# A change to a kernel

A Trainium2 kernel in raw Bass. Each change is traced through the code before it is run; then its result is given, and at the end why.

## The inputs

From the reference program:

~~~python
D_MODEL = 1024
BATCH = 1
SEQ = 512
DEPTH = 1
CHUNK = 64
MEM_LEN = 256
MIX_DIM = D_MODEL
GLA_HEADS = 4
GLA_DV = MIX_DIM // 2 // GLA_HEADS
GLA_DK = GLA_DV // 2
GLA_GATE_RANK = 16
GLA_TAU = 16.0
SB_HEADS = 8
SB_HD = MIX_DIM // 2 // SB_HEADS
SB_BLOCK = 128
MEM_HEADS = 4
MEM_HD = D_MODEL // MEM_HEADS
N_EXPERTS = 32
TOP_K = 4
D_EXPERT = D_MODEL
SWIGLU_LIMIT = 7.0
SWIGLU_ALPHA = 1.702
EXPERT_BLOCK = 128
EPS = 1e-5
Q_G = GLA_HEADS * GLA_DK
V_G = GLA_HEADS * GLA_DV
SB_W = SB_HEADS * SB_HD
IN_SPLITS = (Q_G, Q_G, V_G, GLA_GATE_RANK, V_G, SB_W, SB_W, SB_W)
IN_DIM = sum(IN_SPLITS)
IN_OFFSETS = tuple(int(v) for v in np.cumsum(IN_SPLITS)[:-1])
kernel_name = "hybrid_gla_stickbreak_moe_block"
_drawn_inputs = setup_inputs
def setup_inputs(seed: int = 0) -> dict:
    key = jax.random.key(seed)
    ks = jax.random.split(key, 24)
    def nrm(k, shape, scale):
        return jax.random.normal(k, shape, jnp.float32) * scale
    def gain(k, shape):
        return 1.0 + 0.05 * jax.random.normal(k, shape, jnp.float32)
    L = DEPTH
    return {
        'x': nrm(ks[0], (BATCH, SEQ, D_MODEL), 1.0),
        'mem': nrm(ks[1], (BATCH, MEM_LEN, D_MODEL), 1.0),
        'g_mix': gain(ks[2], (L, D_MODEL)),
        'w_in': nrm(ks[3], (L, D_MODEL, IN_DIM), D_MODEL ** -0.5),
        'w_gla_gate': nrm(ks[4], (L, GLA_GATE_RANK, Q_G), GLA_GATE_RANK ** -0.5),
        'b_gla_gate': nrm(ks[5], (L, Q_G), 0.5),
        'g_gla_head': gain(ks[6], (L, GLA_DV)),
        'w_out': nrm(ks[7], (L, MIX_DIM, D_MODEL), MIX_DIM ** -0.5),
        'g_mem_q': gain(ks[8], (L, D_MODEL)),
        'g_mem_kv': gain(ks[9], (L, D_MODEL)),
        'w_mq': nrm(ks[10], (L, D_MODEL, MEM_HEADS * MEM_HD), D_MODEL ** -0.5),
        'w_mk': nrm(ks[11], (L, D_MODEL, MEM_HEADS * MEM_HD), D_MODEL ** -0.5),
        'w_mv': nrm(ks[12], (L, D_MODEL, MEM_HEADS * MEM_HD), D_MODEL ** -0.5),
        'w_mo': nrm(ks[13], (L, MEM_HEADS * MEM_HD, D_MODEL), (MEM_HEADS * MEM_HD) ** -0.5),
        'g_ffn': gain(ks[14], (L, D_MODEL)),
        'w_router': nrm(ks[15], (L, D_MODEL, N_EXPERTS), D_MODEL ** -0.5),
        'b_router': nrm(ks[16], (L, N_EXPERTS), 0.01),
        'w_gu': nrm(ks[17], (L, N_EXPERTS, D_MODEL, 2 * D_EXPERT), D_MODEL ** -0.5),
        'b_gu': nrm(ks[18], (L, N_EXPERTS, 2 * D_EXPERT), 0.02),
        'w_down': nrm(ks[19], (L, N_EXPERTS, D_EXPERT, D_MODEL), D_EXPERT ** -0.5),
        'b_down': nrm(ks[20], (L, N_EXPERTS, D_MODEL), 0.02),
        'g_final': gain(ks[21], (D_MODEL,)),
    }
def setup_inputs(seed=0):
    import zlib
    import numpy as np
    out = dict(_drawn_inputs(seed))
    spreads = {}
    factors = {'b_gu': 5.846, 'b_down': 6.682}
    for name, (base, spread) in spreads.items():
        noise = np.random.default_rng([zlib.crc32(name.encode()), seed]).standard_normal(out[name].shape)
        drawn = base * np.exp(spread * noise) if base else spread * noise
        out[name] = __import__('jax').numpy.asarray(drawn.astype(out[name].dtype))
    for name, factor in factors.items():
        out[name] = (out[name] * factor).astype(out[name].dtype)
    return out
~~~

## The kernel

This version passes the check below. Parts that the changes do not touch are left out, as marked.

~~~python
from contextlib import ExitStack
import numpy as np
import concourse.bass as bass
from concourse import mybir
F32 = mybir.dt.float32
F32R = mybir.dt.float32r
I32 = mybir.dt.int32
U32 = mybir.dt.uint32
ALU = mybir.AluOpType
ACT = mybir.ActivationFunctionType
AX = mybir.AxisListType
P = 128
T = 512
TT = T // P
D = 1024
KT = D // P
M = 256
MT_ = M // P
# ... lines 19 to 23 left out
MEM_HEADS = 4
# ... lines 25 to 44 left out
        self.names, self.bank, self.taker, self.before = [], {}, {}, {}
        self.last, self.next = {}, 0
    def add(self, name, taker, pool=tuple(range(8))):
        b = pool[self.next % len(pool)]
        self.next += 1
        self.before[name] = self.last.get(b)
        self.last[b] = name
        self.names.append(name)
        self.bank[name], self.taker[name] = b, taker
# ... lines 54 to 74 left out
ATTEND = [("pT", 0), ("pT", 1), ("oc", 0), ("pT", 2), ("pT", 3), ("oc", 1), ("oc", 2), ("oc", 3)]
LAST_ORDER = [(0, 0), (1, 0), (0, 1), (1, 1), (2, 0), (2, 1), (3, 0), (3, 1)]
FINAL = [(0, 0, D), (1, 0, D), (2, 0, D), (3, 0, 512), (3, 512, D)]
def plan_banks():
    plan = Banks()
    for j in range(4):
        plan.add(("qs", j), "dve")
    for j in range(4):
        plan.add(("ks", j), "dve")
    for i in range(TT):
        plan.add(("vs", i), "act" if i % 2 else "dve", pool=(6, 7))
    for p in range(PAIRS):
        for part in (0, 1):
            for g in (BETWEEN if 2 * p + part == 5 else []) + FILL[2 * p + part]:
                plan.add(g, "act" if g in ACT_FILL else "dve", pool=(6, 7))
        plan.add(("av", p), "dve", pool=(6, 7))
    for f in range(4):
        plan.add(("gT", f), "dve", pool=(6, 7))
    for i in range(TT):
        plan.add(("y1", i, 0), "dve", pool=tuple(range(4)))
    for kk in range(4):
        plan.add(("mT", kk), "dve")
# ... lines 97 to 116 stand in the diff
            if part[0] == "h3":
                for u in range(2):
                    plan.add(("h3", part[1], u), "act" if u or part[1] == 3 else "dve", pool=most)
            elif part[0] != "tb":
                plan.add(part, "dve", pool=most)
    plan.add(("table",), "dve", pool=(7,))
    plan.add(("count",), "dve", pool=(1,))
    plan.add(("tgate",), "dve", pool=(6,))
    plan.add(("gatesT",), "dve", pool=(7,))
    return plan
SB_SEG = [(0, 0, 0), (1, 0, 512), (2, 0, 896), (2, 256, 1152)]
SB_COLS = 1280
def build(nc, x, mem, g_mix, w_in, w_gla_gate, b_gla_gate, g_gla_head, w_out, g_mem_q, g_mem_kv,
          w_mq, w_mk, w_mv, w_mo, g_ffn, w_router, b_router, w_gu, b_gu, w_down, b_down, g_final,
          x_t, w_q, gain_cols, b_gu_t, out):
    plan = plan_banks()
    rows_dram = nc.dram_tensor("rows_scratch", [T, D], F32).ap()
    acc_dram = nc.dram_tensor("acc_scratch", [T + PADS, D], F32).ap()
    with ExitStack() as ctx:
        def sb(name, shape, dt=F32):
            return ctx.enter_context(nc.sbuf_tensor(name, shape, dt))
        def sem(name):
            return ctx.enter_context(nc.semaphore(name))
        ring = sb("ring", [P, 6, 4096])
        scratch = ring[:, 4:6, :].rearrange("p a b -> p (a b)")
# ... lines 142 to 147 stand in the diff
        mix_at = nc.sbuf_base
        MIX = sb("MIX", [P, KT, T])
        v_at = nc.sbuf_base
        VSb = sb("VSb", [P, 2048])
        vg_at = nc.sbuf_base
        VGb = sb("VGb", [P, 2048])
        RGb = sb("RGb", [P, 2048])
        STb = sb("STb", [P, 2048])
        q_at = nc.sbuf_base
        QGb = sb("QGb", [P, 1024])
        KDb = sb("KDb", [P, 1024])
        tab_at = nc.sbuf_base
        w_glr_r = sb("w_glr_split", [P, KT, 32], F32R)
        ident = sb("ident", [P, P])
        tri_at = nc.sbuf_base
# ... lines 163 to 165 left out
        before = sb("before", [P, P])
# ... lines 167 to 176 left out
        xn = A[:, :].rearrange("p (i d) -> p i d", i=TT)
        xT = A[:, :].rearrange("p (k t) -> p k t", k=KT)
        rstd_row = STb[:, 0:T]
        w_glr = MIX[:, 5, 0:KT * 16].rearrange("p (k c) -> p k c", k=KT)
        qsT = A[:, 0:2048].rearrange("p (j t) -> p j t", j=4)
        ksT = A[:, 2048:4096].rearrange("p (j t) -> p j t", j=4)
        vs = VSb[:, :].rearrange("p (i c) -> p i c", i=TT)
        sb_w = [scratch[:, 2560 * b:2560 * b + SB_COLS] for b in range(2)]
        sb_sp = [scratch[:, 2560 * b + SB_COLS:2560 * b + 2 * SB_COLS] for b in range(2)]
        kg = scratch[:, 5120:5120 + 1024].rearrange("p (i c) -> p i c", i=TT)
        log_a = scratch[:, 6208:6208 + 1024].rearrange("p (i c) -> p i c", i=TT)
        silu_t = [scratch[:, a:a + 512] for a in (7232, 5120)]
        glrT = KDb[0:33, 0:512]
        kd = KDb[:, :].rearrange("p (i c) -> p i c", i=TT)
        vg = VGb[:, :].rearrange("p (i c) -> p i c", i=TT)
        og = VGb[:, :].rearrange("p (i h d) -> p i h d", i=TT, h=4)
        rg = RGb[:, :].rearrange("p (i c) -> p i c", i=TT)
        qg = QGb[:, :].rearrange("p (j t) -> p j t", j=2)
        state = STb[:, :].rearrange("p (c j d) -> p c j d", c=N_CHUNKS, j=2)
# ... lines 196 to 206 stand in the diff
        logits = QGb[:, 320:448].rearrange("p (i e) -> p i e", i=TT)
        top_v = QGb[:, 448:480].rearrange("p (i k) -> p i k", i=TT)
        top_i = QGb[:, 480:512].rearrange("p (i k) -> p i k", i=TT)
# ... lines 210 to 223 left out
        h3T = [RGb[:, 1024 * b:1024 * b + 1024].rearrange("p (k t) -> p k t", k=KT) for b in range(2)]
        pick_rhs = STb[:, 0:16 * 3 * E].rearrange("p (n c) -> p n c", n=16)
        onehot = pick_rhs[:, :, 0:E]
        in_slot = [a[:, 384 * b:384 * b + K * C].rearrange("p (n c) -> p n c", n=K)
                   for a in (VSb, RGb) for b in range(2)]
# ... lines 229 to 254 left out
        oh_over = RGb[:, 1536:2048].rearrange("p (n e) -> p n e", n=16)
        over_slot = RGb[:, 0:16 * C].rearrange("p (n c) -> p n c", n=16)
        acc_f = KDb[0:C, COLS:2 * COLS]
        extra_row = KDb[0:C - CS, 2 * COLS:3 * COLS].bitcast(I32)
        src_row = KDb[0:C, 3 * COLS:4 * COLS].bitcast(I32)
        item_expert = KDb[:, 320:320 + MAX_ITEMS].bitcast(I32)
        item_col = KDb[:, 384:384 + MAX_ITEMS].bitcast(I32)
        pairs_less_1_i = KDb[:, 448:449].bitcast(I32)
        gather_idx = KDb[0:C, 449:450].bitcast(I32)
        scatter_idx = KDb[0:C - CS, 450:451].bitcast(I32)
        col_row = [KDb[:, 600 + 4 * n:604 + 4 * n] for n in range(2)]
        gate_col, tok_col, extra_gate = [[a[:, n:n + 1] for a in col_row] for n in range(3)]
        bias_col = [KDb[:, 456 + 16 * n:472 + 16 * n] for n in range(2)]
        iota_c = KDb[:, 488:488 + C]
        bonus = KDb[:, 568:600]
# ... lines 270 to 274 left out
        over_rhs = fl[:, 2 * KT * CP:2 * KT * CP + 16 * 3 * MORE].rearrange("p (n c) -> p n c", n=16)
        gl_rows = [A[:, 0:1536], VGb[:, 0:1536]]
        gate_t = [A[:, 1536:2304], RGb[:, 0:768]]
        lin_t = [A[:, 2304:3072], RGb[:, 768:1536]]
        sig_t = [A[:, 3072:3840], STb[:, 0:768]]
        iota_tok = VGb[:, 1536:2048]
        no_sums = VGb[:, 0:D]
        sums_at_end = [gu_half for s in (4, 5) for gu_half in (ring[:, s, 0:D], ring[:, s, 2 * D:3 * D])]
        bias_gates = STb[:, 1536:2048]
        bias_rhs = H[:, 6:8, :].rearrange("p a b -> p (a b)")
        ring_r = nc.alloc_sbuf_tensor_at("ring_split", [P, 6, 4096], F32R, offset=ring_at)
        scratch_r = ring_r[:, 4:6, :].rearrange("p a b -> p (a b)")
        sb_hi = [scratch_r[:, 2560 * b:2560 * b + SB_COLS] for b in range(2)]
        sb_lo = [scratch_r[:, 2560 * b + SB_COLS:2560 * b + 2 * SB_COLS] for b in range(2)]
        neg_tri_r = nc.alloc_sbuf_tensor_at("neg_tri_r", [P, P], F32R, offset=tri_at)
        neg_ones_r = nc.alloc_sbuf_tensor_at("neg_ones_r", [P, P], F32R, offset=tri_at + P * 4)
        H_hi = nc.alloc_sbuf_tensor_at("H_hi", [P, KT, T], F32R, offset=h_at)
        H_lo = nc.alloc_sbuf_tensor_at("H_lo", [P, KT, T], F32R, offset=x_at)
# ... lines 293 to 298 stand in the diff
                                for name, at in (("y_hi", v_at), ("y_lo", v_at + 4096),
                                                 ("slot_tok", mix_at + 4 * 1536))]
        psum = ctx.enter_context(nc.psum_tensor("psum", [P, 8, 512], F32))
        def bank(name):
            return psum[:, plan.bank[name], :]
# ... lines 304 to 328 left out
        s_full = sem("psum_bank_filled")
        s_act_took = sem("bank_emptied_by_act")
# ... lines 331 to 348 left out
        s_kd = sem("decayed_keys_ready")
        s_rgexp = sem("silu_exp_ready")
        s_rgd = sem("silu_gate_ready")
# ... lines 352 to 357 stand in the diff
        s_accinit = sem("extra_sums_zeroed")
        s_zero = sem("zero_rows_built")
        s_x2b = sem("residual_with_bias_ready")
# ... lines 361 to 413 left out
        def wait_filled(eng, name):
            eng.wait_ge(s_full, plan.filled(name))
        def wait_emptied(eng, name):
            eng.wait_ge(s_act_took if plan.taker[name] == "act" else s_dve_took, plan.emptied(name))
# ... lines 418 to 484 left out
        def _(sp):
            for part in range(4):
                ks = slice(2 * part, 2 * part + 2)
                sp.dma_start(xT[:, ks, :], x_t[:, ks, :]).then_inc(s_xT[part], 16)
                sp.dma_start(slot(0)[:, ks, :], w_q[:, ks, :]).then_inc(s_q[part] if part < 3 else s_w[0], 16)
            for n, (s, src, after) in enumerate(LOADS):
# ... lines 491 to 498 left out
                if n == 1:
                    for u in range(2):
                        ks = slice(4 * u, 4 * u + 4)
                        sp.dma_start(slot(s)[:, ks, :], src[:, ks, :]).then_inc(s_w[s] if u else s_khalf, 16)
# ... lines 503 to 518 left out
            for i in range(TT):
                sp.dma_start(acc_dram[i * P:(i + 1) * P, :], no_sums).then_inc(s_accinit, 16)
# ... lines 521 to 534 left out
            sp.dma_start(g_fin, g_final.rearrange("(a d) -> a d", a=1).broadcast_to([P, D])).then_inc(s_gfin, 16)
# ... lines 536 to 568 left out
        def _(pe):
            mm = nc.tensor.matmul
# ... lines 571 to 611 left out
            for part in range(4):
                ks = (2 * part, 2 * part + 1)
# ... lines 614 to 808 left out
            for kk in range(4):
                b = begin(("mT", kk))
                for u in range(2):
                    for mi in range(MT_):
# ... lines 813 to 821 left out
            for c in range(4):
                name = ("mk0", "mk1")[c // 2]
                wait_split(name)
                b = begin(("km", c))
# ... lines 826 to 831 left out
            for mi in range(MT_):
                for half in range(2):
                    name = ("mv0", "mv1")[half]
                    wait_split(name)
                    b = begin(("vm", mi, half))
# ... lines 837 to 839 left out
            for j in range(8):
                name = ("mq0", "mq1")[j // 4]
                wait_split(name)
                b = begin(("qm", j))
# ... lines 844 to 862 stand in the diff
                    for mt in range(MT_):
                        b = begin(("pT", h, mt))
                        for i in range(TT):
                            last = nc.tensor.transpose(b[:, i * P:(i + 1) * P],
# ... lines 867 to 880 stand in the diff
                    mm(psum[:, 2, 0:P], lhsT=ones[:, :], rhs=ident[:, :], start=True, stop=True)
            def route_transpose(i):
                pe.wait_ge(s_res, TT + i + 1)
# ... lines 884 to 889 left out
            def route_logits(i):
# ... lines 891 to 893 left out
                for u in range(2):
                    wait_emptied(pe, ("h3", i, u))
                    for k in range(4 * u, 4 * u + 4):
                        last = mm(b[:, 0:E], lhsT=h3T[i % 2][:, k, :], rhs=w_rt[:, k, :], start=k == 0,
                                  stop=k == KT - 1)
                done(last)
            def route_ranks(i):
                b = begin(("rk", i))
                if i > 0:
                    pe.wait_ge(s_upto, i)
                    mm(b[:, 0:E], lhsT=ones[:, :], rhs=picks_upto[:, i - 1, :], start=True, stop=False)
# ... lines 905 to 908 left out
                done(mm(b[:, 0:E], lhsT=before[:, :], rhs=picks[:, i, :], start=i == 0, stop=True))
            def route_table(i):
# ... lines 911 to 914 left out
                for k in range(K):
                    last = mm(b[0:C, 0:2 * E], lhsT=in_slot[i][:, k, :], rhs=pick_rhs[:, K * i + k, 0:2 * E],
# ... lines 917 to 919 left out
            def route_gates():
                b = begin(("tgate",))
                for i in range(TT):
# ... lines 923 to 925 left out
                    for k in range(K):
                        last = mm(b[0:C, 0:E], lhsT=in_slot[i][:, k, :], rhs=pick_rhs[:, K * i + k, 2 * E:3 * E],
# ... lines 928 to 1165 left out
        def _(act):
# ... lines 1167 to 1170 left out
            def took(name, ins):
                assert plan.taker[name] == "act"
                ch_took[0] += 1
                assert plan.emptied(name) == ch_took[0], name
                ins.then_inc(s_act_took, 1)
# ... lines 1176 to 1179 left out
            def norm_rows(base, col):
                for i in range(TT):
# ... lines 1182 to 1184 left out
                    go(xn[:, i, :], X[:, i, :], ACT.Copy,
                       scale=rstd[:, col + i:col + i + 1]).then_inc(s_xn, 1)
# ... lines 1187 to 1189 left out
            def split_hi(name, u):
# ... lines 1191 to 1194 left out
                go(chunk_part(name, 0)[:, 4 * u:4 * u + 4, :], slot(s)[:, 4 * u:4 * u + 4, :],
                   ACT.Copy).then_inc(s_chi, 1)
# ... lines 1197 to 1200 left out
            for part in range(4):
                act.wait_ge(s_xT[part], 16)
                for k in (2 * part, 2 * part + 1):
                    go(H_hi[:, k, :], xT[:, k, :], ACT.Copy, scale=gcols[:, k:k + 1]).then_inc(s_ahi, 1)
                wait_q(act, part)
                ks = slice(2 * part, 2 * part + 2)
# ... lines 1207 to 1214 left out
            power_half(rstd[:, 0:TT], ssq[:, 0:TT], D).then_inc(s_r0, 1)
            act.wait_ge(s_small, 64)
            go(w_glr_r[:, :, 0:16], w_glr[:, :, :], ACT.Copy).then_inc(s_ahi, 1)
# ... lines 1218 to 1224 left out
            def gate_log():
# ... lines 1226 to 1228 left out
                go(KDb[:, :], KDb[:, :], ACT.Ln, bias=one_col[:, :]).then_inc(s_gzln, 1)
# ... lines 1230 to 1239 left out
            def rg_sigmoid(i):
# ... lines 1241 to 1248 left out
                go(t, t, ACT.Exp, scale=-1.0).then_inc(s_rgexp, 1)
            def og_rstd(tp):
# ... lines 1251 to 1260 left out
                go(rstd[:, cs], rstd[:, cs], ACT.Exp, scale=-0.5).then_inc(s_ogr, 1)
            def gT_hi(f):
                wait_filled(act, ("gT", f))
                go(H_hi[:, f, :], bank(("gT", f)), ACT.Copy, scale=gcols[:, 4 * KT:4 * KT + 1]).then_inc(s_ahi, 1)
# ... lines 1265 to 1273 left out
            def sb_split_hi(h):
                act.wait_ge(s_sbspm, h + 1)
                go(sb_hi[h % 2], sb_sp[h % 2], ACT.Copy).then_inc(s_sbhi, 1)
# ... lines 1277 to 1283 left out
            def mix_hi(f):
                wait_filled(act, ("rg", 3))
                wait_emptied(act, ("av", f - 4))
                go(H_hi[:, f, :], MIX[:, f, :], ACT.Copy).then_inc(s_ahi, 1)
# ... lines 1288 to 1326 left out
            for mi in range(MT_):
                ch.link(go(mem_junk, mem_rows[:, mi, :], ACT.Square, accum_out=ssq[:, 12 + mi:13 + mi]))
            ch.link(power_half(rstd[:, 12:14], ssq[:, 12:14], D))
            for mi in range(MT_):
                ins = go(mem_rows[:, mi, :], mem_rows[:, mi, :], ACT.Copy, scale=rstd[:, 12 + mi:13 + mi])
                if mi == 0:
                    ch.inc(ins)
            ins.then_inc(s_memn, 1)
            def res1(i):
# ... lines 1336 to 1343 stand in the diff
            for k in range(KT):
                wait_filled(act, ("mT", k // 2))
                go(mT_hi[:, k, :], bank(("mT", k // 2))[:, (k % 2) * 256:(k % 2) * 256 + 256], ACT.Copy,
                   scale=gcols[:, 2 * KT + k:2 * KT + k + 1]).then_inc(s_ahi, 1)
# ... lines 1348 to 1355 stand in the diff
                wait_filled(act, ("vm", mi, 1))
                took(("vm", mi, 1), go(vm[:, mi, 512:1024], bank(("vm", mi, 1)), ACT.Copy))
            wait_filled(act, ("mT", 3))
            for k in range(KT):
                wait_filled(act, ("h2T", k))
                go(H_hi[:, k, :], bank(("h2T", k)), ACT.Copy, scale=gcols[:, KT + k:KT + k + 1])\
                    .then_inc(s_ahi, 1)
# ... lines 1363 to 1371 stand in the diff
                for i in range(TT):
                    act.wait_ge(s_smax, TT * hp + i + 1)
                    b = bank(("sc", i, hp))
                    for u in range(2):
                        h = 2 * hp + u
                        c = 4 * i + h
                        ins = go(probs[:, i, h, :], b[:, u * 256:(u + 1) * 256], ACT.Exp,
                                 bias=neg_max[:, c:c + 1], accum_out=row_sum[:, c:c + 1])
                        if u == 0:
                            ch.inc(ins)
# ... lines 1382 to 1389 stand in the diff
                for dt in range(2):
                    wait_filled(act, ("oc", h, dt))
                    go(H_hi[:, 2 * h + dt, :], bank(("oc", h, dt)), ACT.Copy).then_inc(s_ahi, 1)
            def rstd_3(i):
                act.wait_ge(s_res, TT + i + 1)
                ch.link(go(xn[:, i, :], X[:, i, :], ACT.Square, accum_out=ssq[:, 8 + i:9 + i]))
                power_half(rstd[:, 8 + i:9 + i], ssq[:, 8 + i:9 + i], D).then_inc(s_r3, 1)
            def rows_3(i):
                act.wait_ge(s_r3, i + 1)
                go(xn[:, i, :], X[:, i, :], ACT.Copy, scale=rstd[:, 8 + i:9 + i]).then_inc(s_xn, 1)
            def h3_out(i, u=1):
# ... lines 1401 to 1403 left out
                took(("h3", i, u), go(h3T[i % 2][:, 4 * u:4 * u + 4, :].rearrange("p k t -> p (k t)"),
                                      bank(("h3", i, u)), ACT.Copy))
# ... lines 1406 to 1428 left out
            def rows_copy(t, b, big):
                act.wait_ge(s_gused, 4 * t + 4)
                ins = go(gl_rows[b][:, 0:1024].rearrange("p (a b) -> p a b", a=2), psum[:, BANK[b]:BANK[b] + 2, :], ACT.Copy)
                if big:
                    ins = go(gl_rows[b][:, 1024:1536], psum[:, BANK[b] + 2, :], ACT.Copy)
                ins.then_inc(s_srow, 1)
            def sigmoid(t, b, big):
                act.wait_ge(s_sgmin, t + 1)
                n = KT * (CP if big else CS)
                go(sig_t[b][:, 0:n], gate_t[b][:, 0:n], ACT.Sigmoid, scale=ALPHA).then_inc(s_ssig, 1)
# ... lines 1439 to 1466 left out
            for half in range(2):
                at = slice((1 - half) * CS, (2 - half) * CS)
                go(y_hi[at, half, :], psum[at, 2, :], ACT.Copy, scale=gate_col[1][at, :]).then_inc(s_yhi, 1)
            nc.scalar.preload_act_table_set("natural_log_exp_and_others")
            for i in range(TT):
                act.wait_ge(s_xfin, (3, 4, 6, 8)[i])
                ch.link(go(xn[:, i, :], X[:, i, :], ACT.Square, accum_out=ssq[:, i:i + 1]))
                power_half(rstd[:, i:i + 1], ssq[:, i:i + 1], D).then_inc(s_fss, 1)
        @block.vector
        def _(dve):
# ... lines 1477 to 1479 left out
            def took(name, ins):
                assert plan.taker[name] == "dve"
                n_took[0] += 1
                assert plan.emptied(name) == n_took[0], name
                ins.then_inc(s_dve_took, 1)
            def copy_out(name, dst, scale=None):
                wait_filled(dve, name)
                if scale is None:
                    took(name, v.tensor_copy(dst, bank(name)))
                else:
                    took(name, v.tensor_scalar(dst, bank(name), scale, None, ALU.mult))
            def split_lo(name, u):
# ... lines 1492 to 1494 left out
                ks = slice(4 * u, 4 * u + 4)
# ... lines 1496 to 1498 left out
            def split_chunk_lo(name):
                split_lo(name, 0)
                split_lo(name, 1)
# ... lines 1502 to 1505 left out
            for part in range(4):
                ks = slice(2 * part, 2 * part + 2)
# ... lines 1508 to 1517 left out
            v.tensor_copy(rstd_row, bank(("ks", 3))).then_inc(s_rrow, 1)
# ... lines 1519 to 1526 left out
            v.tensor_tensor(w_glr_r[:, :, 16:32], w_glr[:, :, :], w_glr_r[:, :, 0:16].bitcast(F32),
                            ALU.subtract).then_inc(s_alo, 1)
# ... lines 1529 to 1545 left out
            def gla_gate(tp):
                dve.wait_ge(s_ogr, tp + 1)
                dve.wait_ge(s_rgd, 2 * tp + 2)
                for i in (2 * tp, 2 * tp + 1):
                    for h in range(4):
                        c = 16 + 4 * i + h
                        ins = v.scalar_tensor_tensor(og[:, i, h, :], og[:, i, h, :], rstd[:, c:c + 1],
# ... lines 1553 to 1556 left out
            def decay_keys():
                for j in range(2):
                    wait_emptied(dve, ("gs", j))
                for i in range(2):
                    ins = v.tensor_tensor(kd[:, 2 * i:2 * i + 2, :], kd[:, 2 * i:2 * i + 2, :],
# ... lines 1562 to 1565 left out
            def rg_gate(i):
                dve.wait_ge(s_rgexp, i + 1)
                v.tensor_tensor(rg[:, i, :], rg[:, i, :], silu_t[i % 2], ALU.mult).then_inc(s_rgd, 1)
            def fill(g):
# ... lines 1570 to 1595 left out
                elif kind == "U":
                    u = g[1]
                    prev = ("U", u - 1)
                    for step in range(4):
# ... lines 1600 to 1604 left out
                        else:
                            for j in range(2):
                                ins = v.scalar_tensor_tensor(
# ... lines 1608 to 1622 left out
            def log_decay():
                la = log_a.rearrange("p i c -> p (i c)")
                dve.wait_ge(s_gzln, 1)
                v.scalar_tensor_tensor(la, la, 0.0, KDb[:, :], ALU.min, ALU.subtract).then_inc(s_loga, 1)
            def mix_lo(f):
                dve.wait_ge(s_ahi, hi_count(("mix", f)))
                v.tensor_tensor(MIX_lo[:, f, :], MIX[:, f, :], H_hi[:, f, :].bitcast(F32),
                                ALU.subtract).then_inc(s_alo, 1)
# ... lines 1631 to 1661 left out
            split_chunk_lo("rg")
# ... lines 1663 to 1698 left out
            split_chunk_lo("out1")
            def add_residual(stage, i, half):
# ... lines 1701 to 1703 left out
                took((stage, i, half), v.tensor_tensor(X[:, i, o:o + 512], X[:, i, o:o + 512],
                                                       bank((stage, i, half)), ALU.add))
                if half == 1:
# ... lines 1707 to 1713 stand in the diff
            for kk in range(4):
                wait_filled(dve, ("mT", kk))
                dve.wait_ge(s_ahi, hi_count(("mT", 2 * kk + 1)))
# ... lines 1717 to 1721 left out
                        ch.inc(ins)
                took(("mT", kk), ins)
            for i in range(TT):
# ... lines 1725 to 1732 stand in the diff
            copy_out(("vm", 1, 0), vm[:, 1, 0:512])
            for k in range(KT):
                wait_filled(dve, ("h2T", k))
# ... lines 1736 to 1744 stand in the diff
                ch.link(v.reciprocal(row_sum[:, c:c + 2], row_sum[:, c:c + 2]))
                v.tensor_tensor(probs[:, i, 2 * hp:2 * hp + 2, :], probs[:, i, 2 * hp:2 * hp + 2, :],
                                row_sum[:, c:c + 2].unsqueeze(2).broadcast_to([P, 2, M]),
                                ALU.mult).then_inc(s_prob, 1)
            def score_max(i, hp):
                wait_filled(dve, ("sc", i, hp))
                c = 4 * i + 2 * hp
                v.reduce_max(neg_max[:, c:c + 2], bank(("sc", i, hp)).rearrange("p (a b) -> p a b", a=2), AX.X,
                             negate=True).then_inc(s_smax, 1)
            groups = [(i, hp) for hp in range(2) for i in range(TT)]
            for n in range(2 * TT):
                score_max(*groups[n])
                if n > 0:
                    normalize(*groups[n - 1])
# ... lines 1759 to 1765 stand in the diff
                for dt in range(2):
                    wait_filled(dve, ("oc", h, dt))
                    took(("oc", h, dt), rest(MIX_lo[:, 2 * h + dt, :], bank(("oc", h, dt)), 1.0,
                                             H_hi[:, 2 * h + dt, :], ("oc", h, dt)))
            dve.wait_ge(s_route_w, 32)
            v.tensor_tensor(w_rt, w_rt, gcols[:, 3 * KT:4 * KT].unsqueeze(2).broadcast_to([P, KT, E]), ALU.mult)\
                .then_inc(s_wrt, 1)
            def h3_out(i):
# ... lines 1774 to 1776 left out
                took(("h3", i, 0), v.tensor_copy(h3T[i % 2][:, 0:4, :].rearrange("p k t -> p (k t)"),
# ... lines 1778 to 1780 left out
            def choose(i):
                tile = slice(K * i, K * i + K)
                wait_filled(dve, ("lg", i))
                dve.wait_ge(s_r3, i + 1)
                took(("lg", i), v.scalar_tensor_tensor(logits[:, i, :], bank(("lg", i))[:, 0:E],
                                                       rstd[:, 8 + i:9 + i], b_rt, ALU.mult, ALU.add))
# ... lines 1787 to 1789 left out
                v.tensor_single_scalar(neg_v0[:, i:i + 1], top_v[:, i, 0:1], -1.0, ALU.mult).then_inc(s_negv, 1)
# ... lines 1791 to 1804 left out
                ch.inc(v.tensor_scalar(pick_rhs[:, tile, E:2 * E], onehot[:, tile, :], tok_less[:, i:i + 1], None,
                                       ALU.mult))
            def weigh(i):
                tile = slice(K * i, K * i + K)
                dve.wait_ge(s_gexp, i + 1)
                ch.link(v.reciprocal(gsum[:, i:i + 1], gsum[:, i:i + 1]))
                ch.link(v.tensor_scalar(gate4[:, i, :], gate4[:, i, :], gsum[:, i:i + 1], None, ALU.mult))
                ch.inc(v.tensor_tensor(pick_rhs[:, tile, 2 * E:3 * E], onehot[:, tile, :],
                                       over_picks(gate4[:, i, :], E), ALU.mult))
# ... lines 1814 to 1973 left out
            def xT_out(t, b, big):
# ... lines 1975 to 1978 left out
                if big:
                    for u in range(2):
                        ins = v.tensor_tensor(xs[b][:, 4 * u:4 * u + 4, 0:C],
                                              psum[:, BANK[b] + u, 0:4 * C].rearrange("p (k c) -> p k c", k=4),
                                              gains[:, 4 * u:4 * u + 4, :].broadcast_to([P, 4, C]), ALU.mult)
                else:
                    ins = v.tensor_tensor(xs[b][:, :, 0:CS], psum[:, BANK[b], :].rearrange("p (k c) -> p k c", k=KT),
# ... lines 1986 to 1994 left out
            def add_bias(b, u, to, big):
                bias = bias_col[b][:, 8 * u:8 * u + 8].rearrange("p (h b) -> p b h", h=2).unsqueeze(3)
                ins = v.tensor_tensor(to[:, 0:512].rearrange("p (b h c) -> p b h c", b=4, h=2),
                                      psum[:, BANK[b] + u, :].rearrange("p (b h c) -> p b h c", b=4, h=2),
                                      bias.broadcast_to([P, 4, 2, CS]), ALU.add)
                if big:
                    turned = psum[:, BANK[b] + 2, :].rearrange("p (b u h c) -> p u b h c", b=4, u=2, h=2)
                    for half in range(2):
                        ins = v.tensor_tensor(to[:, 512:768].rearrange("p (b h c) -> p h b c", b=4, h=2)[:, half, :, :],
# ... lines 2004 to 2006 left out
            def activate(st, t, b, big):
# ... lines 2008 to 2020 left out
                v.scalar_tensor_tensor(gate, lin, 1.0, gate, ALU.add, ALU.mult).then_inc(s_sact, 1)
# ... lines 2022 to 2027 left out
            def y_out(t, b, big, bank=5, extra=2):
# ... lines 2029 to 2039 left out
                for h in range(2):
                    at = slice(h * CS, h * CS + CS)
                    half = h if b == 0 else 1 - h
                    ins = v.scalar_tensor_tensor(y_lo[at, half, :], psum[at, bank, :], gate_col[b][at, :],
# ... lines 2044 to 2117 left out
            for half in range(2):
                dve.wait_ge(s_yhi, t + 2 + half)
                at = slice((1 - half) * CS, (2 - half) * CS)
                v.scalar_tensor_tensor(y_lo[at, half, :], psum[at, 2, :], gate_col[1][at, :],
                                       y_hi[at, half, :].bitcast(F32), ALU.mult, ALU.subtract).then_inc(s_ylo, 1)
# ... lines 2123 to 2129 left out
            def final_rows(n):
                i, a, b = FINAL[n]
                dve.wait_ge(s_fss, i + 1)
                v.scalar_tensor_tensor(xn[:, i, a:b], X[:, i, a:b], rstd[:, i:i + 1], g_fin[:, a:b], ALU.mult,
                                       ALU.mult).then_inc(s_fout, 1)
# ... lines 2135 to 2143 left out
        def _(pool):
# ... lines 2145 to 2156 left out
            def keep(tile, cmp, cm, step, base=0):
                ch.inc(g.affine_select(out=tile, in_=tile, compare_op=cmp, fill=0.0, base=base,
                                       pattern=[[step, P]], channel_multiplier=cm))
# ... lines 2160 to 2185 left out
                for h in (2 * p + 2, 2 * p + 3):
                    if h < SB_HEADS:
                        mask_softplus(h)
            wait_filled(pool, ("vm", 1, 1))
            g.memset(no_sums, 0.0).then_inc(s_zero, 1)
            wait_filled(pool, ("y2", 0, 0))
            ch.inc(g.memset(tab[:, :, :], 0.0))
            imp = dict(allow_small_or_imprecise_dtypes=True)
            ch.inc(g.iota(iota_e, pattern=[[1, E]], base=0, channel_multiplier=0, **imp))
            ch.inc(g.iota(iota_o, pattern=[[1, 32]], base=0, channel_multiplier=0, **imp))
            ch.inc(g.iota(iota_c, pattern=[[1, C]], base=0, channel_multiplier=0, **imp))
            ch.inc(g.iota(tok_less, pattern=[[P, TT]], base=-T, channel_multiplier=1, **imp))
            ch.inc(g.iota(pad_row, pattern=[[0, 1]], base=T, channel_multiplier=1, **imp))
# ... lines 2199 to 2205 left out
            def first_gather(t):
                if t > 0:
                    pool.wait_ge(s_xt, t)
                g.indirect_dma_start(out=x_rows, out_offset=None, in_=rows_dram[:, :],
                                     in_offset=bass.IndirectOffsetOnAxis(src_row[:, t:t + 1], 0),
                                     bounds_check=T - 1, oob_is_err=False)\
                    .then_inc(s_xrow, 16)
            def rows_in(t, col, slots):
# ... lines 2214 to 2217 left out
                g.indirect_dma_start(out=x_rows[0:slots, :], out_offset=None, in_=rows_dram[:, :],
                                     in_offset=bass.IndirectOffsetOnAxis(gather_idx[0:slots, :], 0),
                                     bounds_check=T - 1, oob_is_err=False)\
                    .then_inc(s_xrow, 16)
            def rows_add(n, col):
                pool.wait_ge(s_yrow, n + 1)
                g.tensor_copy(scatter_idx, extra_row[:, bass.ds(col, 1)]).then_inc(s_sidx, 1)
                pool.wait_ge(s_accinit, 16 * TT)
# ... lines 2226 to 2239 left out
            g.iota(iota_tok, pattern=[[1, T]], base=0, channel_multiplier=0, **imp).then_inc(s_toki, 1)
# ... lines 2241 to 2280 left out
~~~

## The check

Each version is built for the chip and then run in the instruction-level simulator with its race detector on. The run must end, and the outputs must be finite and agree with the reference within bounds. A version can fail by a data race, a semaphore race, a deadlock, NaN or inf, wrong values, a read of memory that it has not written, or a refusal by the build. The simulator fills memory that was never written with NaN and refuses most reads of bytes that still belong to an earlier tile.

## Change 1, to the kernel above

~~~diff
--- before.py
+++ after.py
@@ -97,20 +97,20 @@
     for i in range(TT):
         plan.add(("y1", i, 1), "dve")
     for c in range(4):
-        plan.add(("km", c), "act" if c % 2 else "dve")
+        plan.add(("km", c), "dve")
     for mi in range(MT_):
         for half in range(2):
             plan.add(("vm", mi, half), "act" if half else "dve")
     for k in range(KT):
         plan.add(("h2T", k), "dve")
     for j in range(8):
-        plan.add(("qm", j), "act" if j % 2 else "dve")
+        plan.add(("qm", j), "dve")
     for hp in range(2):
         for i in range(TT):
             plan.add(("sc", i, hp), "act")
     for step in ATTEND:
         for part in range(2):
-            plan.add(step + (part,), "act" if step[0] == "pT" and part else "dve")
+            plan.add(step + (part,), "dve")
     most = tuple(range(7))
     for step in ROUTE:
         for part in step[3:] + (step[:3],):
@@ -142,6 +142,7 @@
         x_at = nc.sbuf_base
         ring_at = x_at - 4 * 6 * 4096
         X = sb("X", [P, TT, D])
+        a_at = nc.sbuf_base
         A = sb("A", [P, 4096])
         h_at = nc.sbuf_base
         H = sb("H", [P, KT, T])
@@ -196,11 +197,8 @@
         gla_junk = MIX[:, 0, 0:P]
         mem_rows = VSb[:, :].rearrange("p (i d) -> p i d", i=MT_)
         mem_junk = STb[:, 0:D]
-        kmT = RGb[:, :].rearrange("p (k m) -> p k m", k=KT)
         vm = STb[:, :].rearrange("p (i d) -> p i d", i=MT_)
-        qmT = A[:, :].rearrange("p (j t) -> p j t", j=8)
         probs = scratch[:, 0:4096].rearrange("p (i h m) -> p i h m", i=TT, h=MEM_HEADS)
-        probsT = scratch[:, 4096:8192].rearrange("p (h m t) -> p h m t", h=MEM_HEADS, m=MT_)
         neg_max = QGb[:, 0:16]
         row_sum = QGb[:, 16:32]
         w_rt = QGb[:, 32:32 + KT * E].rearrange("p (k e) -> p k e", k=KT)
@@ -293,6 +291,14 @@
         MIX_lo = nc.alloc_sbuf_tensor_at("MIX_lo", [P, KT, T], F32R, offset=mix_at)
         x_first = nc.alloc_sbuf_tensor_at("x_first", [P, TT, D], F32, offset=vg_at)
         mT_hi = nc.alloc_sbuf_tensor_at("mT_hi", [P, KT, M], F32R, offset=vg_at)
+        qm_hi = nc.alloc_sbuf_tensor_at("qm_hi", [P, KT, T], F32R, offset=a_at)
+        qm_lo = scratch_r[:, 4096:8192].rearrange("p (j t) -> p j t", j=KT)
+        km_hi = nc.alloc_sbuf_tensor_at("km_hi", [P, KT, M], F32R, offset=vg_at + 8192)
+        km_lo = nc.alloc_sbuf_tensor_at("km_lo", [P, KT, M], F32R, offset=v_at)
+        vm_hi = nc.alloc_sbuf_tensor_at("vm_hi", [P, MT_, D], F32R, offset=vg_at)
+        vm_lo = nc.alloc_sbuf_tensor_at("vm_lo", [P, MT_, D], F32R, offset=vg_at + 16384)
+        pT_hi = scratch_r[:, 4096:8192].rearrange("p (h m t) -> p h m t", h=MEM_HEADS, m=MT_)
+        pT_lo = nc.alloc_sbuf_tensor_at("pT_lo", [P, MEM_HEADS, MT_, T], F32R, offset=a_at)
         mT_lo = nc.alloc_sbuf_tensor_at("mT_lo", [P, KT, M], F32R, offset=q_at)
         tab = nc.alloc_sbuf_tensor_at("slot_table", [P, COLS, 4], F32, offset=tab_at)
         y_hi, y_lo, slot_tok = [nc.alloc_sbuf_tensor_at(name, [P, 2, 512], F32R, offset=at)
@@ -352,6 +358,11 @@
         s_ogr = sem("gla_rstd_ready")
         s_og = sem("gla_rows_ready")
         s_memn = sem("mem_rows_normed")
+        s_kmhi = sem("mem_keys_hi_ready")
+        s_vmhi = sem("mem_values_hi_ready")
+        s_vmlo = sem("mem_values_lo_ready")
+        s_qmhi = sem("mem_queries_hi_ready")
+        s_pthi = sem("turned_probs_hi_ready")
         s_smax = sem("score_max_ready")
         s_prob = sem("probs_normalized")
         s_rowsout = sem("rows_stored")
@@ -844,19 +855,21 @@
                 done(contract_split(b, lambda lo, k: chunk_part(name, lo)[:, k, (j % 4) * P:(j % 4 + 1) * P],
                                     lambda lo, k: (MIX_lo if lo else H_hi)[:, k, :],
                                     before_k=lambda n, k: wait_emptied(pe, ("h2T", k))))
-            for name in (("qm", 6), ("qm", 7), ("km", 2), ("km", 3)):
-                wait_emptied(pe, name)
+            wait_emptied(pe, ("km", 3))
             for hp in range(2):
+                wait_emptied(pe, ("qm", 4 * hp + 3))
                 for i in range(TT):
                     b = begin(("sc", i, hp))
                     for u in range(2):
-                        h = 2 * hp + u
                         for dt in range(2):
-                            last = mm(b[:, u * 256:(u + 1) * 256], lhsT=qmT[:, 2 * h + dt, i * P:(i + 1) * P],
-                                      rhs=kmT[:, 2 * h + dt, :], start=dt == 0, stop=dt == 1)
+                            j = 4 * hp + 2 * u + dt
+                            for n, (lo_q, lo_k) in enumerate(((0, 0), (0, 1), (1, 0))):
+                                last = mm(b[:, u * 256:(u + 1) * 256],
+                                          lhsT=(qm_lo if lo_q else qm_hi)[:, j, i * P:(i + 1) * P],
+                                          rhs=(km_lo if lo_k else km_hi)[:, j, :],
+                                          start=dt == 0 and n == 0, stop=dt == 1 and n == 2)
                     done(last)
-            for name in (("vm", 1, 0), ("vm", 1, 1)):
-                wait_emptied(pe, name)
+            pe.wait_ge(s_vmlo, 1)
             for stage, h in ATTEND:
                 if stage == "pT":
                     pe.wait_ge(s_prob, TT * (h // 2 + 1))
@@ -867,14 +880,17 @@
                                                        probs[:, i, h, mt * P:(mt + 1) * P], ident[:, :])
                         done(last)
                 else:
-                    for mt in range(MT_):
-                        wait_emptied(pe, ("pT", h, mt))
+                    pe.wait_ge(s_pthi, 2 * h + 2)
                     for dt in range(2):
                         b = begin(("oc", h, dt))
-                        for mt in range(MT_):
-                            o = h * 256 + dt * P
-                            last = mm(b, lhsT=vm[:, mt, o:o + P], rhs=probsT[:, h, mt, :],
-                                      start=mt == 0, stop=mt == 1)
+                        o = h * 256 + dt * P
+                        for n, (lo_v, lo_p) in enumerate(((0, 0), (1, 0), (0, 1))):
+                            if lo_p:
+                                wait_emptied(pe, ("pT", h, 1))
+                            for mt in range(MT_):
+                                last = mm(b, lhsT=(vm_lo if lo_v else vm_hi)[:, mt, o:o + P],
+                                          rhs=(pT_lo if lo_p else pT_hi)[:, h, mt, :],
+                                          start=n == 0 and mt == 0, stop=n == 2 and mt == 1)
                         done(last)
             def keep_clock(n):
                 for _ in range(n):
@@ -1336,8 +1352,8 @@
                 act.wait_ge(s_res, i + 1)
             def km_out(c):
                 wait_filled(act, ("km", c))
-                took(("km", c), go(kmT[:, 2 * c:2 * c + 2, :].rearrange("p a b -> p (a b)"),
-                                   bank(("km", c)), ACT.Copy))
+                go(km_hi[:, 2 * c:2 * c + 2, :].rearrange("p a b -> p (a b)"), bank(("km", c)), ACT.Copy)\
+                    .then_inc(s_kmhi, 1)
             act.wait_ge(s_rgd, TT)
             split_chunk_hi("mk0")
             wait_filled(act, ("mT", 0))
@@ -1348,8 +1364,10 @@
             split_chunk_hi("mk1")
             norm_rows(res1, 4)
             split_chunk_hi("mv0")
+            km_out(0)
             km_out(1)
             split_chunk_hi("mv1")
+            km_out(2)
             km_out(3)
             split_chunk_hi("mq0")
             for mi in range(MT_):
@@ -1363,9 +1381,12 @@
             act.dma_start(w_rt, w_router[0].rearrange("(k p) e -> p k e", p=P)).then_inc(s_route_w, 16)
             act.dma_start(b_rt, b_router[0:1, :].broadcast_to([P, E])).then_inc(s_route_w, 16)
             split_chunk_hi("mq1")
-            for j in (1, 3, 5, 7):
+            for name in (("vm", 1, 0), ("vm", 1, 1)):
+                wait_emptied(act, name)
+            go(vm_hi[:, :, :], vm, ACT.Copy).then_inc(s_vmhi, 1)
+            for j in range(8):
                 wait_filled(act, ("qm", j))
-                took(("qm", j), go(qmT[:, j, :], bank(("qm", j)), ACT.Copy, scale=1.0 / 16.0))
+                go(qm_hi[:, j, :], bank(("qm", j)), ACT.Copy, scale=1.0 / 16.0).then_inc(s_qmhi, 1)
                 if j == 5:
                     split_chunk_hi("mo0")
             for hp in range(2):
@@ -1382,8 +1403,9 @@
                     took(("sc", i, hp), ins)
             for stage, h in ATTEND:
                 if stage == "pT":
-                    wait_filled(act, ("pT", h, 1))
-                    took(("pT", h, 1), go(probsT[:, h, 1, :], bank(("pT", h, 1)), ACT.Copy))
+                    for mt in range(MT_):
+                        wait_filled(act, ("pT", h, mt))
+                        go(pT_hi[:, h, mt, :], bank(("pT", h, mt)), ACT.Copy).then_inc(s_pthi, 1)
                     if h == 3:
                         split_chunk_hi("mo1")
                     continue
@@ -1707,7 +1729,12 @@
                     dve.wait_ge(s_dve_took, n_took[0])
                     dve.sem_inc(s_res, 1)
             def km_out(c):
-                copy_out(("km", c), kmT[:, 2 * c:2 * c + 2, :].rearrange("p a b -> p (a b)"))
+                wait_filled(dve, ("km", c))
+                dve.wait_ge(s_kmhi, c + 1)
+                ks = slice(2 * c, 2 * c + 2)
+                took(("km", c), v.tensor_tensor(km_lo[:, ks, :].rearrange("p a b -> p (a b)"), bank(("km", c)),
+                                                km_hi[:, ks, :].rearrange("p a b -> p (a b)").bitcast(F32),
+                                                ALU.subtract))
             for i in range(TT):
                 add_residual("y1", i, 0)
             split_chunk_lo("mk0")
@@ -1725,8 +1752,10 @@
                 add_residual("y1", i, 1)
             split_chunk_lo("mk1")
             km_out(0)
+            km_out(1)
             split_chunk_lo("mv0")
             km_out(2)
+            km_out(3)
             split_chunk_lo("mv1")
             copy_out(("vm", 0, 0), vm[:, 0, 0:512])
             split_chunk_lo("mq0")
@@ -1736,9 +1765,15 @@
                 took(("h2T", k), rest(MIX_lo[:, k, :], bank(("h2T", k)), gcols[:, KT + k:KT + k + 1],
                                       H_hi[:, k, :], ("h2T", k)))
             split_chunk_lo("mq1")
-            for j in (0, 2, 4, 6):
-                copy_out(("qm", j), qmT[:, j, :], 1.0 / 16.0)
-            split_chunk_lo("mo0")
+            dve.wait_ge(s_vmhi, 1)
+            v.tensor_tensor(vm_lo[:, :, :], vm, vm_hi[:, :, :].bitcast(F32), ALU.subtract).then_inc(s_vmlo, 1)
+            for j in range(8):
+                wait_filled(dve, ("qm", j))
+                dve.wait_ge(s_qmhi, j + 1)
+                took(("qm", j), v.scalar_tensor_tensor(qm_lo[:, j, :], bank(("qm", j)), 1.0 / 16.0,
+                                                       qm_hi[:, j, :].bitcast(F32), ALU.mult, ALU.subtract))
+                if j == 5:
+                    split_chunk_lo("mo0")
             def normalize(i, hp):
                 wait_emptied(dve, ("sc", i, hp))
                 c = 4 * i + 2 * hp
@@ -1759,7 +1794,11 @@
             normalize(TT - 1, 1)
             for stage, h in ATTEND:
                 if stage == "pT":
-                    copy_out(("pT", h, 0), probsT[:, h, 0, :])
+                    for mt in range(MT_):
+                        wait_filled(dve, ("pT", h, mt))
+                        dve.wait_ge(s_pthi, 2 * h + mt + 1)
+                        took(("pT", h, mt), v.tensor_tensor(pT_lo[:, h, mt, :], bank(("pT", h, mt)),
+                                                            pT_hi[:, h, mt, :].bitcast(F32), ALU.subtract))
                     if h == 3:
                         split_chunk_lo("mo1")
                     continue
~~~

### Trace

1. Hunks in order.
 - `plan_banks`: takers of ("km",1), ("km",3), odd ("qm",j) and ("pT",h,1) move from act to dve; order and pools are unchanged.
 - Layout: `a_at` is recorded before A. `kmT`, `qmT` and `probsT` go; `qm_hi/lo`, `km_hi/lo`, `vm_hi/lo`, `pT_hi/lo` come.
 - Five semaphores are added.
 - PE: scores become three products per dt, and oc three products per mt; the waits change.
 - ACT: `km_out` for 0 to 3, `vm_hi`, all eight qm, and both pT parts, each without `took`.
 - DVE: the lo halves take the banks; `split_chunk_lo("mo0")` moves inside the qm loop.

2. Addresses, in bytes from v_at: VSb 0..8192, VGb (vg_at) 8192..16384, RGb 16384..24576, STb 24576..32768, QGb (q_at) 32768..36864, KDb 36864..40960.
 - `km_hi` at vg_at+8192 is RGb: 8·256·4 = 8192 bytes, the old kmT.
 - `km_lo` at v_at is VSb, 8192 bytes.
 - `vm_hi` at vg_at is VGb: 2·1024·4 = 8192 bytes.
 - `vm_lo` at vg_at+16384 is STb, the same bytes as `vm`.
 - `qm_hi` at a_at is A: 8·512·4 = 16384 bytes, all of A. `pT_lo`: 4·2·512·4 = 16384 bytes, also A.
 - `qm_lo` and `pT_hi` are scratch words 4096..8192, ring slot 5. probs holds scratch 0..4096, slot 4.
 No allocation runs over its neighbour.

3. Does `km_lo` overwrite `mem_rows` in VSb? mem_rows is transposed by PE into ("mT",kk). DVE reaches km_out(0) only after `took(("mT", kk), ins)` for all kk behind `wait_filled(dve, ("mT", kk))`, so those transposes are complete. Its ACT writers precede the transposes. y_hi, at the same v_at, is used only in the expert phase. VSb is free.

4. Does `km_hi` in RGb race with an earlier reader? x_first at vg_at spans T·D/128 = 16 KiB, hence VGb and RGb; its readers are early. rg was read by the gates before the gT transposes. The old kmT halves 1 and 3 were written by ACT in the same place in its program, after `split_chunk_hi("mk1")`, `norm_rows(res1, 4)` and `split_chunk_hi("mv0")`. km_out(0) now stands directly before km_out(1), with `wait_filled(act, ("km", 0))`. The km matmuls consume H-style mT operands produced after y1's sources, and res1 waits for y1 to be added, whose inputs are the gated rows. RGb is dead by then.

5. Does `vm_hi` in VGb overwrite mT_hi, which is also at vg_at? mT_hi is the operand of the km and vm matmuls, with size 8·256·4 = 8192. ACT waits `wait_emptied(act, ("vm", 1, 0))` and ("vm",1,1). The last vm group in PE order is (1,1), and its emptying follows its fill, so all PE matmuls of km and vm are complete in program order. Could mT_lo matter? It is at q_at, untouched here. But Pool writes VGb too: `no_sums = VGb[:, 0:D]`, with `wait_filled(pool, ("vm", 1, 1))` then `g.memset(no_sums, 0.0)`. no_sums is VGb columns 0..1024, that is bytes 0..4096 of VGb. `vm_hi[:, 0, :]` is 1024 words, exactly those bytes.

6. Is that memset ordered against `vm_hi`? Pool's only printed wait is the fill of ("vm",1,1); ACT's writer waits until the vm banks are emptied. Both become eligible after the same fill, and no line makes ACT wait for s_zero or Pool wait for s_vmhi. Then SP runs `sp.dma_start(acc_dram[i * P:(i + 1) * P, :], no_sums)` four times, reading the same bytes, each raising s_accinit.
 The new hunks contain no wait on s_zero or s_accinit before `go(vm_hi[:, :, :], vm, ACT.Copy)`. ACT's waits there are ("vm",1,0) on s_dve_took and ("vm",1,1) on s_act_took, ACT's own count. DVE and PE also have none.

7. Could an unchanged wait order them transitively? Between the vm takes and the vm_hi copy, ACT runs the h2T copies, two DMAs and `split_chunk_hi("mq1")`. The h2T banks come from PE transposes, which depend on norm rows, not on Pool. mq1 is filled by an SP load. If SP's load of mq1 or a chunk stood behind the no_sums stores, SP would have waited for s_zero first; that gives a path Pool memset → SP → mq1 load → ACT. The printed store loop follows the whole `for n, (s, src, after) in enumerate(LOADS):` loop and sits after lines 503 to 518, so it is not ahead of the loads in that loop. The loads after it cannot reach back to mq1. The stores raise s_accinit; the printed waiter on it is Pool's `pool.wait_ge(s_accinit, 16 * TT)` in the much later rows_add. The wait between memset and stores is in lines left out, but does not affect ACT.

8. What follows from the overlap? The memset writes VGb words 0..1024 while ACT writes, or PE and DVE read, the same words. On a schedule where Pool is prompt, its memset starts as soon as vm(1,1) fills and may finish long before ACT copies; values of attention would then hold, but acc_dram would receive vm_hi instead of zeros if the SP stores run after ACT's copy. The stores come behind all of LOADS, and later loads such as mo1 need slots freed after the vm copy, if they are in that list (the list is left out). In the before version no_sums had VGb to itself after mT_hi died, so nothing else wrote those bytes there. Either way the accesses carry no order, which a race detector reports regardless of timing.

9. Remaining places. `vm_lo` writes STb in place over `vm`: DVE reads vm element by element with equal address, same size, so the in-place form is exact overlap; s_vmhi orders it after ACT's read. DVE's own vm(·,0) writes and ACT's vm(·,1) writes precede s_vmhi by the two waits, and mi = 0 takes are covered by the counts being cumulative.

10. `pT_lo` overwrites `qm_hi` in A, and `pT_hi` overwrites `qm_lo`. ACT writes pT_hi after `wait_filled(act, ("pT", 0, 0))`; PE issues that transpose after all sc matmuls, and matmuls complete in program order, so readers are done. DVE's pT_lo waits s_pthi, which is later still. For `qm_hi` over xn in A: the h2T transposes read xn, and qm(0) fills after them in PE order.

11. PE waits: s_vmlo 1; `wait_emptied(pe, ("qm", 4 * hp + 3))` covers js 0..3 then 4..7, since score hp uses j = 4hp+2u+dt. `s_pthi` 2h+2 matches ATTEND order, h ascending. For h = 1, oc(0) comes after pT 0 and 1, so ACT's order agrees. qm fills against `mo0` at j == 5: both engines split after item 5, with no inverted dependency. Each DVE subtraction takes one PSUM input, and ACT reads each bank before DVE through s_kmhi, s_qmhi or s_pthi, so no bank is shared in time.

12. Weighing. Layouts, counts and bank handovers hold. The fault is VGb words 0..1024, written by Pool's `g.memset(no_sums, 0.0)` and read by SP's acc_dram stores, while `vm_hi` is written there with no wait on s_zero or s_accinit. The detector should meet it at the ACT copy or at the stores. Wrong accumulated sums would come behind it. The forecast is a data race; the residual doubt lies in omitted SP and ACT lines.

Verdict before the run: it fails with a data race (chance of passing: 7 in 100).

### Result

The version failed with a data race.

~~~text
RaceCondition: Single-core race (core 0)
WRITE(vm_hi_60) without proper synchronization with prior op WRITE(VGb) which is Pool instruction #87, but this WRITE is only synchronized with Pool instructions through #86.
Prior Instruction I-6236 :  PL Memset wait:S[psum_bank_filled]>=68 out=[dt.float32@VGb_set:[[2048, 128], [1, 1024]]] mode=Const constant=0  update:S[zero_rows_built]++1
Current Instruction I-4424 : ACT Activation wait:S[bank_emptied_by_act]>=9 out=[dt.float32r@vm_hi_60_set:[[2048, 128], [1, 2048]]] in=[dt.float32@STb_set:[[2048, 128], [1, 2048]], 0, 1, 0] func=ActivationFunctionType.Copy  update:S[mem_values_hi_ready]++1
~~~

## Trying a fix

Steps 5 and 6 found this fault. `Memset` of `VGb` is `g.memset(no_sums, 0.0)`, Pool instruction #87; `WRITE(vm_hi_60)` is ACT's copy, ordered only through Pool's #86. Delaying the memset until `("oc", 3, 1)` is filled retires every reader of `vm_hi` first.

~~~diff
--- before.py
+++ after.py
@@ -2226,5 +2226,5 @@
                     if h < SB_HEADS:
                         mask_softplus(h)
-            wait_filled(pool, ("vm", 1, 1))
+            wait_filled(pool, ("oc", 3, 1))
             g.memset(no_sums, 0.0).then_inc(s_zero, 1)
             wait_filled(pool, ("y2", 0, 0))
~~~

The last `oc` fill follows every PE read of `vm_hi`, and PE's earlier wait on `s_vmlo` carries the ACT write and the DVE read with it. Pool's next wait, `("y2", 0, 0)`, comes later in PE order anyway. The new risk is SP: its zero stores wait longer, which deadlocks if a load that attention needs stands behind them; `LOADS` likely holds those. A hidden conflict of `qm_lo` with ring slot 5 also remains possible. Chance of passing: 72 in 100.

The patched version passed the check.

The run confirms that the later memset passes the whole check, and that the longer SP wait does not deadlock; it was not run on a chip. The patch cures the fault: `vm_hi` keeps VGb until the last `oc` group has filled. The memset can then no longer run while attention reads `vm_hi`. The forecast's remarks on `LOADS` and ring slot 5 were guesses at left-out lines.

## Why change 1 failed

The deciding rule: a write must be ordered after every earlier read and write of the same bytes, and two waits on the fill of ("vm",1,1) or on what follows it do not order Pool and ACT with each other, unless what one of them waits for comes, directly or through other engines, after the other's access.

In the passing kernel the memset was safe from the mT readers: the last `vm` fill ended PE's reads of `mT_hi`, and `vm` itself lay in STb.

A chip could be harmed as well: the Trainium skill's architecture page calls unsynced concurrent access to one memory a real hazard. A late memset would zero `vm_hi` for mt 0, and a late SP store would put `vm_hi` into `acc_dram` instead of zeros. Neither was run.

The trace in hindsight. Step 5 found the shared bytes and step 6 showed that no printed wait orders them. The result settles the open path of step 7: no transitive order reaches #87. It names the ACT copy, as step 12 allowed; the stores' reads were not reported. In the patched version the memset follows the last reader of `vm_hi`, and the stores follow the memset by the wait that step 7 places in left-out lines.

Step 8 is false in "nothing else wrote those bytes there": `rows_copy` writes `gl_rows[1]`, VGb[:, 0:1536], in the expert phase. Step 11 is false in "Each DVE subtraction takes one PSUM input": the `vm_lo` subtraction reads `vm` and `vm_hi`, which both lie in SBUF. Neither slip touches the verdict.

Steps 7 and 8 rested on left-out SP lines. "RGb is dead by then" in step 4 was partly a guess, since not every line that may read RGb is printed.

To carry over. When a new buffer is laid over an old region by address, list every other view of those bytes, including a memset on another engine and the DMAs that read it, and find an order, direct or through other engines, between each access there and every access of the new buffer, its readers included; two waits on the same earlier event do not order the two.
